# A change to a kernel

A Trainium2 kernel in Tile. Each change is traced through the code before it is run; then its result is given, and at the end why.

## The inputs

From the reference program:

~~~python
D_MODEL = 2048
BATCH = 1
SEQ = 256
DEPTH = 1
CHUNK = 64
N_META = 16
D_MIX = D_MODEL
D_POOL = D_MIX // 2
POOL_WINDOWS = (2, 4, 8, 16)
N_POOL_GROUPS = len(POOL_WINDOWS)
POOL_GROUP = D_POOL // N_POOL_GROUPS
D_ATT = D_MIX - D_POOL
HEAD_DIM = 128
N_HEADS = D_ATT // HEAD_DIM
D_IN = D_POOL + 3 * D_ATT + N_HEADS
D_FF = ((8 * D_MODEL // 3 + 255) // 256) * 256
Q_BLOCK = 128
EPS = 1e-6
kernel_name = "hymba_pool_fox_macaron_block"
_drawn_inputs = setup_inputs
def setup_inputs(seed: int = 0) -> dict:
    key = jax.random.key(seed)
    ks = jax.random.split(key, 20)
    f32 = jnp.float32
    def nrm(k, shape, s):
        return jax.random.normal(k, shape, f32) * s
    def gain(k, shape):
        return 1.0 + 0.05 * jax.random.normal(k, shape, f32)
    return {
        "x": jax.random.normal(ks[0], (BATCH, SEQ, D_MODEL), f32),
        "meta_tokens": nrm(ks[1], (N_META, D_MODEL), 1.0),
        "ffn1_norm": gain(ks[2], (DEPTH, D_MODEL)),
        "ffn1_w_gate": nrm(ks[3], (DEPTH, D_MODEL, D_FF), D_MODEL ** -0.5),
        "ffn1_w_up": nrm(ks[4], (DEPTH, D_MODEL, D_FF), D_MODEL ** -0.5),
        "ffn1_w_down": nrm(ks[5], (DEPTH, D_FF, D_MODEL), D_FF ** -0.5),
        "mix_norm": gain(ks[6], (DEPTH, D_MODEL)),
        "w_in": nrm(ks[7], (DEPTH, D_MODEL, D_IN), D_MODEL ** -0.5),
        "b_forget": jax.random.uniform(ks[8], (DEPTH, N_HEADS), f32, minval=1.0, maxval=5.0),
        "q_norm": gain(ks[9], (DEPTH, HEAD_DIM)),
        "k_norm": gain(ks[10], (DEPTH, HEAD_DIM)),
        "pool_w": nrm(ks[11], (DEPTH, N_POOL_GROUPS, POOL_GROUP, POOL_GROUP), POOL_GROUP ** -0.5),
        "pool_scale": 1.0 + 0.1 * jax.random.normal(ks[12], (DEPTH, D_POOL), f32),
        "w_out": nrm(ks[13], (DEPTH, D_MIX, D_MODEL), D_MIX ** -0.5),
        "ffn2_norm": gain(ks[14], (DEPTH, D_MODEL)),
        "ffn2_w_gate": nrm(ks[15], (DEPTH, D_MODEL, D_FF), D_MODEL ** -0.5),
        "ffn2_w_up": nrm(ks[16], (DEPTH, D_MODEL, D_FF), D_MODEL ** -0.5),
        "ffn2_w_down": nrm(ks[17], (DEPTH, D_FF, D_MODEL), D_FF ** -0.5),
    }
def setup_inputs(seed=0):
    import zlib
    import numpy as np
    out = dict(_drawn_inputs(seed))
    spreads = {}
    factors = {'q_norm': 6.121, 'k_norm': 6.045, 'ffn2_norm': 3.357}
    for name, (base, spread) in spreads.items():
        noise = np.random.default_rng([zlib.crc32(name.encode()), seed]).standard_normal(out[name].shape)
        drawn = base * np.exp(spread * noise) if base else spread * noise
        out[name] = __import__('jax').numpy.asarray(drawn.astype(out[name].dtype))
    for name, factor in factors.items():
        out[name] = (out[name] * factor).astype(out[name].dtype)
    return out
~~~

## The kernel

This version passes the check below. Parts that the changes do not touch are left out, as marked.

~~~python
from contextlib import ExitStack
import concourse.bass as bass
import concourse.tile as tile
from concourse import mybir
from concourse._compat import with_exitstack
from concourse.masks import make_causal_mask, make_identity
F32 = mybir.dt.float32
F32R = mybir.dt.float32r
BF16 = mybir.dt.bfloat16
AF = mybir.ActivationFunctionType
ALU = mybir.AluOpType
P = 128
D = 2048
ND = D // P
FF = 5632
NF = FF // P
META = 16
SEQ = 256
L = META + SEQ
NH = 8
EPS = 1e-6
HALF = 8
KHALVES = ((0, HALF), (HALF, ND))
THIRDS = ((0, 16), (16, 32), (32, 44))
WINDOWS = (2, 4, 8, 16)
G1, GM, G2, GQ, GK, PSC, BF = 0, 16, 32, 48, 49, 50, 58
NPAR = 64
GLO = 32
@with_exitstack
def hymba_block(ctx: ExitStack, tc: tile.TileContext, t, out: bass.AP):
    nc = tc.nc
    const = ctx.enter_context(tc.tile_pool(name="const", bufs=1))
# ... lines 33 to 47 stand in the diff
    nc.vector.memset(zero, 0.0)
    zero = zero.bitcast(BF16)
    warm = ps_a("warm")
    for _ in range(9):
        nc.tensor.matmul(warm, zero[:, :P], zero[:, :512], start=True, stop=True)
    ones = tmp.tile([P, L], F32, tag="eb", name="one")[:, :P]
    nc.vector.memset(ones, 1.0)
    onesr = const.tile([P, P], F32R, tag="onesr", name="onesr")
    nc.vector.tensor_copy(onesr, ones)
    ident = const.tile([P, P], F32, tag="ident", name="ident")
    make_identity(nc, ident)
    identb = const.tile([P, P], BF16, tag="identb", name="identb")
    make_identity(nc, identb)
# ... lines 61 to 67 stand in the diff
        nc.sync.dma_start(
# ... lines 69 to 75 stand in the diff
            nc.vector.tensor_tensor(out=lo, in0=src, in1=hi.bitcast(F32), op=ALU.subtract)
        else:
            nc.scalar.activation(hi, src, AF.Copy, scale=scale)
            nc.vector.scalar_tensor_tensor(
                out=lo, in0=src, scalar=scale, in1=hi.bitcast(F32), op0=ALU.mult, op1=ALU.subtract
            )
        return x
    class Norm:
        def __init__(self, name, off):
            self.name, self.off, self.n, self.acc = name, off, L - off, None
            self.R = tmp1.tile([P, L], F32, tag="R", name=f"R_{name}")[:, : self.n]
        def add(self, i):
            sq = tmp.tile([P, L], F32, tag="sq", name=f"sq_{self.name}{i}")[:, : self.n]
            if self.acc is None:
                self.acc = tmp1.tile([P, L], F32, tag="acc", name=f"acc_{self.name}")[:, : self.n]
                nc.scalar.activation(self.acc, h[i][:, self.off :], AF.Square)
            else:
                nc.scalar.activation(sq, h[i][:, self.off :], AF.Square)
                nc.vector.tensor_add(self.acc, self.acc, sq)
        def finish(self):
            ps = ps_b(f"ps_{self.name}")[:, : self.n]
            nc.tensor.matmul(ps, onesr.bitcast(F32), self.acc, start=True, stop=True)
            v = tmp1.tile([P, L], F32, tag="nv", name=f"v_{self.name}")[:, : self.n]
            nc.vector.tensor_scalar(v, ps, 1.0 / D, EPS, op0=ALU.mult, op1=ALU.add)
            rsqrt(self.R, v, self.n, self.name)
    def rsqrt(out_, v, n, name):
        y = tmp1.tile([P, 2 * L], F32, tag="ry", name=f"ry_{name}")[:, :n]
        s = tmp1.tile([P, 2 * L], F32, tag="rs", name=f"rs_{name}")[:, :n]
        nc.scalar.activation(y, v, AF.Ln)
        nc.scalar.activation(y, y, AF.Exp, scale=-0.5)
        nc.vector.tensor_mul(s, y, y)
# ... lines 107 to 116 stand in the diff
        if n != SEQ or not apart:
            nc.tensor.matmul(ps[:, :n], wh, x[:, 0, :], start=first, stop=False)
            nc.tensor.matmul(ps[:, :n], wh, x[:, 1, :], start=False, stop=False)
            nc.tensor.matmul(ps[:, :n], wl, x[:, 0, :], start=False, stop=last)
            return
        if last:
            nc.tensor.matmul(ps[:, SEQ:], wl, x[:, 0, :], start=False, stop=False)
        nc.tensor.matmul(
            ps.rearrange("p (a n) -> p a n", a=2), wh, x, start=first, stop=last
        )
        if not last:
            nc.tensor.matmul(ps[:, SEQ:], wl, x[:, 0, :], start=False, stop=False)
    def halves(ps, n, apart):
        return [ps[:, :SEQ], ps[:, SEQ:]] if apart else [ps[:, :n]]
    def total(ps, n, name):
        if n != SEQ:
            return ps[:, :n]
        s = tmp.tile([P, L], F32, tag="pw", name=name)[:, :SEQ]
        nc.vector.tensor_reduce(
# ... lines 136 to 181 stand in the diff
        def gate_up(js, pieces, before):
            pss = {}
            def start():
                for j in js:
                    pss[j, 0], pss[j, 1] = ps_a(f"{name}g{j}"), ps_b(f"{name}u{j}")
            C(start)
            for k0, k1 in pieces:
                C(lambda k0=k0, k1=k1: before(k0, k1))
                for j in js:
                    for w in range(2):
                        def mul(whl, j=j, w=w, k0=k0, k1=k1):
                            for k in range(k0, k1):
                                mm3(pss[j, w], whl, x[k], k - k0, k == 0, k == ND - 1)
                        hf = k0 // HALF
                        W(wgu[j, w, hf, :, k0 - hf * HALF : k1 - hf * HALF, :], k1 - k0, mul)
            def evac():
                for j in js:
                    a = tmp.tile([P, L], F32, tag="ea", name=f"{name}a{j}")[:, :T]
                    b = tmp.tile([P, L], F32, tag="eb", name=f"{name}b{j}")[:, :T]
                    nc.vector.tensor_mul(a, total(pss[j, 0], T, f"{name}ta{j}"), norm.R)
                    nc.scalar.activation(a, a, AF.Silu)
                    nc.vector.tensor_mul(b, total(pss[j, 1], T, f"{name}tb{j}"), norm.R)
                    nc.vector.tensor_mul(b, b, a)
                    g[j] = split(b, T, f"g{j % 16}", name=f"{name}s{j}")
            return evac
        def down(d, third):
            f0, f1 = THIRDS[third]
            pss = {}
            apart = T == SEQ and (third, d) != (len(THIRDS) - 1, ND - 1)
            for s in range(f0, f1, HALF):
                nk = min(HALF, f1 - s)
                def mul(whl, s=s, nk=nk):
                    if s == f0:
                        pss[0] = ps_a(f"{name}d{third}_{d}")
                    for k in range(s, s + nk):
                        mm3(pss[0], whl, g[k], k - s, k == f0, k == f1 - 1, apart)
                W(wd[s // HALF, d, :, :nk, :], nk, mul)
            def evac():
                for part in halves(pss[0], T, apart):
                    nc.vector.scalar_tensor_tensor(
                        out=h[d][:, off:], in0=part, scalar=0.5, in1=h[d][:, off:],
                        op0=ALU.mult, op1=ALU.add,
                    )
                if third == len(THIRDS) - 1:
                    after(d)
            C(evac)
        for third, (f0, f1) in enumerate(THIRDS):
            held = []
            j = f0
            while j < f1:
                if first and j == 0:
                    held.append(gate_up((0, 1), FIRST, first[0]))
                    held.append(gate_up((2,), KHALVES, first[1]))
                    j = 3
                else:
                    held.append(gate_up((j,), KHALVES, lambda k0, k1: None))
                    j += 1
                if len(held) > 1 or j == 1:
                    C(norm.finish)
                for evac in held:
                    C(evac)
                held = []
            for d in range(ND):
                down(d, third)
    x1 = {}
    norm1 = Norm("n1", 0)
    def prep1(k0, k1):
        for k in range(k0, k1):
            x1[k] = split(h[k], L, f"x{k}", scale=par[:, G1 + k : G1 + k + 1], name=f"x1_{k}")
    def add1(k0, k1):
        for k in range(k0, k1):
            norm1.add(k)
    x2 = {}
    nm = {}
    def after1(d):
        if d == 0:
            nm["mix"] = Norm("nm", 0)
        nm["mix"].add(d)
        x2[d] = split(h[d], L, f"x{d}", scale=par[:, GM + d : GM + d + 1], name=f"x2_{d}")
    ffn("f1", t["wgu1"], t["wd1"], x1, norm1, 0, after1, (prep1, add1))
    cu = {}
    heads = [dict() for _ in range(NH)]
    mix = {}
    def in_tile(j, evac, off=0):
        pss = {}
        for hf in range(2):
            def mul(whl, hf=hf):
                if hf == 0:
                    pss[0] = ps_a(f"z{j}")
                for k in range(HALF):
                    kk = hf * HALF + k
                    mm3(pss[0], whl, x2[kk][:, :, off:], k, kk == 0, kk == ND - 1)
            W(t["win"][j, hf], HALF, mul)
        C(lambda: evac(total(pss[0], L - off, f"zt{j}")))
    def gates_tile(evac):
        pss = {}
        for hf in range(2):
            def mul(whl, hf=hf):
                if hf == 0:
                    pss[0] = ps_a("zf")
                for k in range(HALF):
                    kk = hf * HALF + k
                    for part in range(2):
                        nc.tensor.matmul(
# ... lines 286 to 292 stand in the diff
    p3 = tmp1.tile([P, SEQ], F32R, tag="p3", name="p3")
    def prepare():
        one = tmp.tile([P, L], F32, tag="sq", name="one2")
        nil = tmp.tile([P, L], F32, tag="sq", name="nil")
        nc.gpsimd.memset(one, 1.0)
        nc.gpsimd.memset(nil, 0.0)
        for pl in range(2):
            nc.scalar.copy(cu["k"][:, pl, :], one)
        for x in v3s + [p3]:
# ... lines 302 to 308 stand in the diff
        cu["q"][hd] = q
        for a, n in ((2, 0), (3, 1)):
            nc.gpsimd.dma_start(
                out=q[r + a : r + a + 1, :], in_=cu["c"][n][hd : hd + 1, META:]
            )
    def forget(ps):
        R = nm["mix"].R
        x, e, d, p = (
            tmp.tile([P, L], F32, tag=n, name=f"f_{n}")[:NH, :] for n in ("pz", "pz", "pm", "pm")
        )
        nc.scalar.copy(x, ps[GLO : GLO + NH, :])
        nc.vector.tensor_add(x, ps[:NH, :], x)
        nc.vector.tensor_mul(x, x, R[:NH, :])
        nc.vector.tensor_scalar_add(x, x, par[:NH, BF : BF + 1])
        nc.scalar.activation(e, x, AF.Abs)
        nc.scalar.activation(e, e, AF.Exp, scale=-1.0)
        nc.vector.tensor_scalar_add(d, e, 2.0)
        nc.vector.reciprocal(d, d)
        nc.vector.tensor_mul(e, e, d)
# ... lines 328 to 330 left out
        for c in (15, 13, 11, 9, 7, 5, 3):
            if c == 9:
                yield
            nc.vector.scalar_tensor_tensor(
                out=p, in0=p, scalar=1.0 / c, in1=d, op0=ALU.add, op1=ALU.mult
            )
        nc.vector.scalar_tensor_tensor(out=p, in0=p, scalar=1.0, in1=e, op0=ALU.add, op1=ALU.mult)
        yield
        nc.vector.tensor_scalar_min(x, x, 0.0)
        nc.vector.scalar_tensor_tensor(out=x, in0=p, scalar=-2.0, in1=x, op0=ALU.mult, op1=ALU.add)
        nc.vector.memset(p, 1.0)
        nc.vector.tensor_tensor_scan(
            out=d, data0=p, data1=x, initial=0.0, op0=ALU.mult, op1=ALU.add
        )
        yield
        c = [
            pool.tile([P, L], F32R, tag=tag, name=f"c{n}")[:NH, :]
            for n, (pool, tag) in enumerate(((tmp1, "cq0"), (tmp1, "cq1"), (tmp, "pr"), (tmp, "sq")))
        ]
        nc.scalar.copy(c[0], d)
        nc.vector.tensor_tensor(out=c[1], in0=d, in1=c[0].bitcast(F32), op=ALU.subtract)
        nc.scalar.activation(c[2], d, AF.Copy, scale=-1.0)
        nc.vector.scalar_tensor_tensor(
            out=c[3], in0=d, scalar=-1.0, in1=c[2].bitcast(F32), op0=ALU.mult, op1=ALU.subtract
# ... lines 355 to 359 left out
    M3 = 3 * META
    def thrice(src, tag, lo, name):
        x = tmp.tile([P, 2, M3], F32R, tag=tag, name=name)[:, : src.shape[1], :]
        hi = [i for i in range(3) if i != lo]
        for i in hi:
            nc.scalar.copy(x[:, :, i * META : (i + 1) * META], src)
        nc.vector.tensor_tensor(
            out=x[:, :, lo * META : (lo + 1) * META], in0=src,
            in1=x[:, :, hi[0] * META : (hi[0] + 1) * META].bitcast(F32), op=ALU.subtract,
        )
        return x
    def evac_kqv(hd, what):
        def f(ps):
            H = heads[hd]
            R = nm["mix"].R
            o = META if what == "q" else 0
            z = tmp.tile([P, L], F32, tag=f"z{what}", name=f"z{what}{hd}")[:, o:]
            nc.vector.tensor_mul(z, ps, R[:, o:])
            H[what] = z
            if what == "v":
                H["vm"] = thrice(z[:, None, :META], "vm", 1, f"vm{hd}")
            else:
                if "sq" not in H:
                    H["sq"] = tmp1.tile([P, 2 * L], F32, tag="nvkq", name=f"sqkq{hd}")
                part = slice(0, L) if what == "k" else slice(L, L + SEQ)
                nc.scalar.activation(H["sq"][:, part], z, AF.Square)
        return f
    gqs = const.tile([P, 1], F32, tag="gqs", name="gqs")
    nc.vector.tensor_scalar_mul(gqs, par[:, GQ : GQ + 1], 1.0 / (P ** 0.5))
    def st_sq(hd):
        H = heads[hd]
        n = L + SEQ
        sq = H["sq"][:, :n]
        sh, sl = (tmp1.tile([P, 2 * L], F32R, tag=f"sq{w}", name=f"sq{w}{hd}")[:, :n] for w in "hl")
        nc.scalar.copy(sh, sq)
        nc.vector.tensor_tensor(out=sl, in0=sq, in1=sh.bitcast(F32), op=ALU.subtract)
        H["sq"] = sh, sl
    def st_norm(hd):
        H = heads[hd]
# ... lines 399 to 423 left out
    def st_vt(hd):
        H = heads[hd]
        v = H["v"]
        vm = H["vm"]
        ps = ps_b(f"vt{hd}")
# ... lines 429 to 438 left out
    SW = P + META + L
    def st_qk(hd):
        H = heads[hd]
        ps = ps_b(f"s{hd}")
        for q0, q1, nk, s0 in QB:
# ... lines 444 to 452 left out
        pr = tmp.tile([P, SW], F32, tag="pr", name=f"pr{hd}")
        st = tmp.tile([P, 8], F32, tag="st", name=f"st{hd}")
        for b, (q0, q1, nk, s0) in enumerate(QB):
# ... lines 456 to 460 left out
        for b, (q0, q1, nk, s0) in enumerate(QB):
# ... lines 462 to 467 left out
    def st_pt(hd):
        H = heads[hd]
        pr = H["pr"]
# ... lines 471 to 476 left out
        nc.tensor.transpose(ps1[:, P : 2 * P], pr[:, b + META : b + META + P], ident)
        nc.tensor.transpose(ps1[:, 2 * P : 3 * P], pr[:, b + META + P : b + L], ident)
        pt1 = tmp1.tile([P, P], F32, tag="pt1", name=f"pt1_{hd}")
        nc.scalar.copy(p3[:M3, :], ps0[:M3, : 2 * P])
        pt0 = pair(tmp1, ps1[:, : 2 * P], "pt0", f"pt0_{hd}")
        nc.vector.tensor_copy(pt1, ps1[:, 2 * P : 3 * P])
        H["pt"] = pt0, pt1
    def st_pv(hd):
        H = heads[hd]
        pt0, pt1 = H["pt"]
        vt0, vt1, v3 = H["vt"]
        ps = ps_b(f"o{hd}")[:, :SEQ]
        nc.tensor.matmul(ps, v3, p3, start=True, stop=False)
# ... lines 490 to 492 left out
        mix[NH + hd] = split(ps, SEQ, f"g{NH + hd}", name=f"mix{NH + hd}")
    pooled = {}
    def evac_pool(c):
        def f(ps):
            R = nm["mix"].R
            w = WINDOWS[c // 2]
            off = META - w
            n = L - off
            p0 = tmp.tile([P, L], F32, tag="pz", name=f"pz{c}")[:, :n]
            nc.vector.tensor_mul(p0, ps, R[:, off:])
            s, step = p0, 1
            while step < w:
                s2 = tmp.tile([P, L], F32, tag="pw", name=f"pw{c}_{step}")[:, :n]
                a = 2 * step - 1
                nc.vector.tensor_add(s2[:, a:], s[:, a:], s[:, a - step : n - step])
                s, step = s2, 2 * step
            m = tmp.tile([P, SEQ], F32, tag="pm", name=f"pm{c}")
            nc.vector.scalar_tensor_tensor(
                out=m, in0=s[:, w:], scalar=1.0 / w, in1=p0[:, w:], op0=ALU.mult, op1=ALU.subtract
            )
            pooled[c] = split(m, SEQ, f"pl{c % 4}", name=f"pl{c}")
        return f
    def pool_mix(half):
        def mul(whl):
            for gi in range(2):
                gr = 2 * half + gi
                for dt in range(2):
                    ps = ps_b(f"pmx{gr}_{dt}")
                    for ct in range(2):
                        mm3(ps, whl, pooled[2 * gr + ct], gi * 4 + ct * 2 + dt, ct == 0, ct == 1, apart=False)
                    d = 2 * gr + dt
                    mix[d] = split(ps[:, :SEQ], SEQ, f"g{d}", scale=par[:, PSC + d : PSC + d + 1], name=f"mix{d}")
        return mul
    at = {}
    def later(slot, fn, *a):
        at.setdefault(slot, []).append(lambda: fn(*a))
    for hd in range(NH):
# ... lines 530 to 538 left out
    def gates_evac(ps):
        nm["mix"].finish()
        cu["steps"] = forget(ps)
        next(cu["steps"])
    gates_tile(gates_evac)
    order = []
    for hd in range(NH):
        order += [(16 + hd, evac_kqv(hd, "k")), (8 + hd, evac_kqv(hd, "q")), (24 + hd, evac_kqv(hd, "v"))]
    order += [(c, evac_pool(c)) for c in range(6)]
    tail = [(c, evac_pool(c)) for c in (6, 7)]
    def first_token(j):
        return META - WINDOWS[j // 2] if j < 8 else META if j < 16 else 0
    for n, (j, ev) in enumerate(order):
        in_tile(j, ev, first_token(j))
        if n == 1:
            C(prepare)
        if n < 4:
            C(lambda: next(cu["steps"], None))
        for fn in at.get(n, ()):
            C(fn)
    W(t["pw"][0], HALF, pool_mix(0))
    for j, ev in tail:
        in_tile(j, ev, first_token(j))
    for s in sorted(at):
# ... lines 563 to 570 stand in the diff
                wps[d] = ps_a(f"wo{d}")
            for k in range(HALF):
# ... lines 573 to 588 stand in the diff
    out_half(1, 0)
    out_half(0, 1)
    out_evac(0)
    out_half(1, 1)
    out_evac(1)
    for d in range(2, ND):
# ... lines 595 to 610 stand in the diff
    return w.reshape(k // P // HALF, HALF, P, n // P, P).transpose(3, 0, 2, 1, 4)
def kernel(**inputs):
    import numpy as np
    import concourse.bacc as bacc
    from concourse.bass_utils import run_bass_kernel_spmd
    f = {k: np.asarray(v) for k, v in inputs.items()}
# ... lines 617 to 628 stand in the diff
    arrays["win"] = _tiles(win)
    arrays["wout"] = _tiles(f["w_out"][0])[:, ::-1]
    pw = f["pool_w"][0].reshape(2, 2, 2, P, 2, P)
    arrays["pw"] = pw.transpose(0, 3, 1, 2, 4, 5).reshape(2, P, HALF, P)
    par = np.zeros((P, NPAR), np.float32)
    for c, n in ((G1, "ffn1_norm"), (GM, "mix_norm"), (G2, "ffn2_norm")):
        par[:, c : c + ND] = f[n][0].reshape(ND, P).T
    par[:, GQ] = f["q_norm"][0]
    par[:, GK] = f["k_norm"][0]
    par[:, PSC : PSC + 8] = f["pool_scale"][0].reshape(8, P).T
    par[:NH, BF] = f["b_forget"][0]
    arrays["par"] = par
    nc = bacc.Bacc("TRN2", target_bir_lowering=False, num_devices=1)
    ins, t = {}, {}
    for n, a in arrays.items():
# ... lines 644 to 652 stand in the diff
~~~

## The check

Each version is built for the chip and then run in the instruction-level simulator with its race detector on. The run must end, and the outputs must be finite and agree with the reference within bounds. A version can fail by a data race, a semaphore race, a deadlock, NaN or inf, wrong values, a read of memory that it has not written, or a refusal by the build. The simulator fills memory that was never written with NaN and refuses most reads of bytes that still belong to an earlier tile. Tile gives a tile its slot at its first write; tiles of one tag take their slots in the order in which the code first writes them, while other ready work may be reordered; a deadlock over slots is found when the kernel is built. The race detector takes semaphore waits and drains, with what follows from them, as order. Queue order serves between TensorE's matmuls and transposes, except in the row-tile case below; on another engine it does not order a compute instruction's write after an earlier compute instruction's read, whatever the distance. It also counts as data races, when nothing orders them, two engines on one PSUM bank and 32-partition quadrant, reads included; two matmuls from different row tiles of one tiling mode into one bank and quadrant; and two Pool instructions in which different Q7 cores both read or both write the same 16 partitions, the cores being counted from each operand's start partition. A wait on an engine's compute instruction covers its earlier compute instructions. Most reads of SBUF or PSUM bytes last written under another tensor's name are refused, padding included.

## Change 1, to the kernel above

~~~diff
--- before.py
+++ after.py
@@ -33,15 +33,25 @@
     rawp = ctx.enter_context(tc.tile_pool(name="rawp", bufs=6))
     hip = ctx.enter_context(tc.tile_pool(name="hip", bufs=4))
     lop = ctx.enter_context(tc.tile_pool(name="lop", bufs=4))
-    actp = ctx.enter_context(tc.tile_pool(name="actp", bufs=1))
-    tmp = ctx.enter_context(tc.tile_pool(name="tmp", bufs=2))
-    tmp1 = ctx.enter_context(tc.tile_pool(name="tmp1", bufs=1))
-    psa = ctx.enter_context(tc.tile_pool(name="psa", bufs=4, space=bass.MemoryType.PSUM))
-    psb = ctx.enter_context(tc.tile_pool(name="psb", bufs=4, space=bass.MemoryType.PSUM))
+    hsp = ctx.enter_context(tc.tile_pool(name="hsp", bufs=1, side="right"))
+    first_x, first_g, first_t = (ctx.enter_context(ExitStack()) for _ in range(3))
+    xp = first_x.enter_context(tc.tile_pool(name="xp", bufs=1, side="right"))
+    gp = first_g.enter_context(tc.tile_pool(name="gp", bufs=1))
+    tmp = first_t.enter_context(tc.tile_pool(name="tmp", bufs=2))
+    tmp1 = first_t.enter_context(tc.tile_pool(name="tmp1", bufs=1))
+    psa = first_t.enter_context(tc.tile_pool(name="psa", bufs=4, space=bass.MemoryType.PSUM))
+    psb = first_t.enter_context(tc.tile_pool(name="psb", bufs=4, space=bass.MemoryType.PSUM))
+    later_pools = {}
+    def late_pool(key, **kw):
+        later_pools[key] = ctx.enter_context(
+            tc.tile_pool(name=key, reuse_waits="tile", **kw)
+        )
+    def ps_q(name):
+        return later_pools["psq"].tile([P, 512], F32, tag="q", name=name)
     def ps_a(name):
-        return psa.tile([P, 512], F32, tag="a", name=name)
+        return ps_q(name) if "psq" in later_pools else psa.tile([P, 512], F32, tag="a", name=name)
     def ps_b(name):
-        return psb.tile([P, 512], F32, tag="b", name=name)
+        return ps_q(name) if "psq" in later_pools else psb.tile([P, 512], F32, tag="b", name=name)
     par = const.tile([P, NPAR], F32, tag="par", name="par")
     nc.sync.dma_start(out=par, in_=t["par"])
     zero = tmp.tile([P, L], F32, tag="ea", name="zero")
@@ -61,7 +71,7 @@
     maskb = const.tile([P, P], BF16, tag="maskb", name="maskb")
     make_causal_mask(nc, maskb, mask_val=-1e30)
     nc.scalar.preload_act_table_set("natural_log_exp_and_others")
-    hs = [const.tile([P, 4, L], F32, tag=f"h{q}", name=f"h{q}") for q in range(4)]
+    hs = [hsp.tile([P, 4, L], F32, tag=f"h{q}", name=f"h{q}") for q in range(4)]
     h = [hs[k // 4][:, k % 4, :] for k in range(ND)]
     FIRST = ((0, 2), (2, 4), (4, 6), (6, 8), (8, 12), (12, 16))
     def load_h(k0, k1):
@@ -69,7 +79,7 @@
             out=hs[k0 // 4][:, k0 % 4 : k0 % 4 + k1 - k0, :], in_=t["h0"][:, k0:k1, :]
         )
     def split(src, n, tag, scale=None, name=""):
-        x = actp.tile([P, 2, L], F32R, tag=tag, name=name)[:, :, :n]
+        x = (xp if tag[0] == "x" else gp).tile([P, 2, L], F32R, tag=tag, name=name)[:, :, :n]
         hi, lo = x[:, 0, :], x[:, 1, :]
         if scale is None:
             nc.scalar.copy(hi, src)
@@ -107,10 +117,10 @@
         nc.vector.scalar_tensor_tensor(out=s, in0=s, scalar=-0.5, in1=v, op0=ALU.mult, op1=ALU.mult)
         nc.vector.scalar_tensor_tensor(out=out_, in0=s, scalar=1.5, in1=y, op0=ALU.add, op1=ALU.mult)
     items = []
-    def W(src, nk, fn, gates=False):
-        items.append(("w", src, nk, fn, gates))
+    def W(src, nk, fn, split=None, ahead=2):
+        items.append(("w", src, nk, fn, split or split_w, ahead))
     def C(fn):
-        items.append(("c", None, 0, fn, False))
+        items.append(("c", None, 0, fn, None, 0))
     def mm3(ps, whl, x, k, first, last, apart=True):
         wh, wl = whl[0][:, k, :], whl[1][:, k, :]
         n = x.shape[-1]
@@ -136,46 +146,53 @@
             out=s, in_=ps.rearrange("p (a n) -> p n a", a=2), axis=mybir.AxisListType.X, op=ALU.add
         )
         return s
+    def split_w(raw, name):
+        nk = raw.shape[1]
+        hi = hip.tile([P, HALF, P], F32R, tag="hi", name=f"hi{name}")[:, :nk, :]
+        nc.scalar.copy(hi, raw)
+        lo = lop.tile([P, HALF, P], F32R, tag="lo", name=f"lo{name}")[:, :nk, :]
+        nc.vector.tensor_tensor(out=lo, in0=raw, in1=hi.bitcast(F32), op=ALU.subtract)
+        return hi, lo
+    def split_gates(raw, name):
+        hi = hip.tile([P, HALF, P], F32R, tag="hi", name=f"hi{name}")
+        nc.scalar.copy(hi, raw)
+        src, dst = raw[:, :, GLO : GLO + NH], hi[:, :, GLO : GLO + NH]
+        nc.vector.tensor_tensor(out=dst, in0=src, in1=dst.bitcast(F32), op=ALU.subtract)
+        return hi, None
     def run(items):
-        DMA_AHEAD, SPLIT_AHEAD = 5, 2
+        DMA_AHEAD = 5
         ws = [i for i, it in enumerate(items) if it[0] == "w"]
+        loads, count = [], 0
+        for i in ws:
+            count += items[i][1] is not None
+            loads.append(count)
         raws, splits = {}, {}
         st = {"d": 0, "s": 0}
         def do_dma():
             n = st["d"]
-            _, src, nk, _, _ = items[ws[n]]
+            _, src, nk, _, _, _ = items[ws[n]]
             if n % 4 == 0 and n < 4 * len(FIRST):
                 load_h(*FIRST[n // 4])
-            raw = rawp.tile([P, HALF, P], F32, tag="raw", name=f"raw{n}")[:, :nk, :]
-            nc.sync.dma_start(out=raw, in_=src)
-            raws[n] = raw
+            if src is not None:
+                raw = rawp.tile([P, HALF, P], F32, tag="raw", name=f"raw{n}")[:, :nk, :]
+                nc.sync.dma_start(out=raw, in_=src)
+                raws[n] = raw
             st["d"] += 1
         def do_split():
             n = st["s"]
-            _, _, nk, _, gates = items[ws[n]]
-            raw = raws.pop(n)
-            hi = hip.tile([P, HALF, P], F32R, tag="hi", name=f"hi{n}")[:, :nk, :]
-            nc.scalar.copy(hi, raw)
-            if gates:
-                lo = None
-                src, dst = raw[:, :, GLO : GLO + NH], hi[:, :, GLO : GLO + NH]
-                nc.vector.tensor_tensor(out=dst, in0=src, in1=dst.bitcast(F32), op=ALU.subtract)
-            else:
-                lo = lop.tile([P, HALF, P], F32R, tag="lo", name=f"lo{n}")[:, :nk, :]
-                nc.vector.tensor_tensor(out=lo, in0=raw, in1=hi.bitcast(F32), op=ALU.subtract)
-            splits[n] = (hi, lo)
+            splits[n] = items[ws[n]][4](raws.pop(n, None), n)
             st["s"] += 1
         n = 0
-        for kind, _, _, fn, _ in items:
-            while st["d"] < min(n + 1 + DMA_AHEAD, len(ws)):
+        for kind, _, _, fn, _, ahead in items:
+            while st["d"] < len(ws) and loads[st["d"]] - loads[n] <= DMA_AHEAD:
                 do_dma()
             if kind == "c":
                 fn()
                 continue
-            while st["s"] < min(n + 1 + SPLIT_AHEAD, len(ws)):
+            while st["s"] < min(n + 1 + ahead, len(ws)):
                 do_split()
             fn(splits.pop(n))
-            n += 1
+            n = min(n + 1, len(ws) - 1)
     def ffn(name, wgu, wd, x, norm, off, after, first=()):
         T = L - off
         g = {}
@@ -286,7 +303,7 @@
                             pss[0][:, :L], whl[0][:, k, :], x2[kk][:, part, :],
                             start=kk + part == 0, stop=kk == ND - 1 and part == 1,
                         )
-            W(t["win"][32, hf], HALF, mul, gates=True)
+            W(t["win"][32, hf], HALF, mul, split_gates)
         C(lambda: evac(pss[0][:, :L]))
     cu["k"] = tmp1.tile([P, 2, L], F32R, tag="cuk", name="cuk")
     v3s = [tmp1.tile([P, P], F32R, tag=f"v3_{i}", name=f"v3_{i}") for i in range(2)]
@@ -302,7 +319,7 @@
             nc.scalar.copy(x, nil[:, : x.shape[-1]])
     def st_cuq(hd):
         r = 32 * (hd % 4)
-        q = actp.tile([P, 2, L], F32R, tag=f"g{NH + hd}", name=f"cuq{hd}")[:, 0, :SEQ]
+        q = gp.tile([P, 2, L], F32R, tag=f"g{NH + hd}", name=f"cuq{hd}")[:, 0, :SEQ]
         one = onesr.bitcast(F32)[:, :1]
         nc.scalar.activation(q, one.to_broadcast([P, SEQ]), AF.Copy, scale=0.0)
         nc.scalar.copy(q[r : r + 2, :], one[r : r + 2, :].to_broadcast([2, SEQ]))
@@ -563,8 +580,46 @@
         if s >= len(order):
             for fn in at[s]:
                 C(fn)
-    x3 = {}
+    def kinds(n):
+        return ["S" if i in (2, 4, 6) and i < n - 1 else "P" for i in range(n)]
+    def operands(src, kind, base, ext, name):
+        m = 4 if kind == "S" else 2
+        b = base.rearrange("p s (a n) -> p s a n", a=4)
+        nc.scalar.copy(b[:, 0], src)
+        nc.vector.tensor_tensor(out=b[:, 1], in0=src, in1=b[:, 0].bitcast(F32), op=ALU.subtract)
+        s = later_pools["x3p"].tile([P, 4, P], F32, tag="t2", name=f"s{name}")[:, :m, :]
+        if kind == "S":
+            nc.vector.tensor_sub(s[:, :2], src[:, :2], src[:, 1:4:2])
+            nc.vector.tensor_sub(s[:, 2], src[:, 0], s[:, 1])
+            nc.vector.tensor_sub(s[:, 3], src[:, 2], s[:, 2])
+        else:
+            nc.vector.tensor_sub(s, src[:, 0:4:2], src[:, 1:4:2])
+        nc.scalar.copy(ext[:, 0], s)
+        nc.vector.tensor_tensor(out=ext[:, 1], in0=s, in1=ext[:, 0].bitcast(F32), op=ALU.subtract)
+    class Side:
+        def __init__(self, pool, key, n):
+            self.pool, self.key, self.kinds = pool, key, kinds(n)
+            self.base, self.ext = {}, {}
+        def alloc(self, u, name):
+            pool = later_pools[self.pool]
+            m = 4 if self.kinds[u] == "S" else 2
+            self.base[u] = pool.tile([P, 2, 4 * P], F32R, tag=f"{self.key}b{u}", name=f"{name}b{u}")
+            self.ext[u] = pool.tile([P, 2, m, P], F32R, tag=f"{self.key}e{u}", name=f"{name}e{u}")
+        def block(self, u, which):
+            where = {"A11": 0, "A21": 1, "A12": 2, "A22": 3}
+            if which in where:
+                x = self.base[u].rearrange("p s (a n) -> p s a n", a=4)[:, :, where[which]]
+            else:
+                x = self.ext[u][:, :, {"W3": 0, "W1": 1, "W2": 2, "W4": 3, "D1": 0, "D2": 1}[which]]
+            return x[:, 0], x[:, 1]
     wps = {}
+    def swap():
+        first_x.close()
+        first_t.close()
+        late_pool("x3p", bufs=1, side="right")
+        late_pool("psq", bufs=8, space=bass.MemoryType.PSUM)
+    C(swap)
+    side3 = Side("x3p", "x", ND // 2)
     def out_half(d, hf):
         def mul(whl):
             if hf == 0:
@@ -573,16 +628,29 @@
                 src = mix[NH + k] if hf == 0 else mix[k]
                 mm3(wps[d], whl, src, k, hf == 0 and k == 0, hf == 1 and k == HALF - 1)
         W(t["wout"][d, hf], HALF, mul)
+    f2n = {}
     def out_evac(d):
         def f():
+            x3p = later_pools["x3p"]
             for part in halves(wps[d], SEQ, True):
                 nc.vector.tensor_add(h[d][:, META:], part, h[d][:, META:])
             if d == 0:
-                nm["f2"] = Norm("n2", META)
-            nm["f2"].add(d)
-            x3[d] = split(
-                h[d][:, META:], SEQ, f"x{d}", scale=par[:, G2 + d : G2 + d + 1], name=f"x3_{d}"
-            )
+                f2n["acc"] = x3p.tile([P, SEQ], F32, tag="acc2", name="acc_n2")
+                nc.scalar.activation(f2n["acc"], h[d][:, META:], AF.Square)
+            else:
+                sq = x3p.tile([P, SEQ], F32, tag="sq2", name=f"sq_n2{d}")
+                nc.scalar.activation(sq, h[d][:, META:], AF.Square)
+                nc.vector.tensor_add(f2n["acc"], f2n["acc"], sq)
+            u = d // 2
+            if d % 2 == 0:
+                f2n["a"] = x3p.tile([P, 4, P], F32, tag="t1", name=f"a3_{u}")
+                side3.alloc(u, "x3")
+            nc.scalar.activation(
+                f2n["a"][:, d % 2 * 2 : d % 2 * 2 + 2, :].rearrange("p a n -> p (a n)"),
+                h[d][:, META:], AF.Copy, scale=par[:, G2 + d : G2 + d + 1],
+            )
+            if d % 2 == 1:
+                operands(f2n["a"], side3.kinds[u], side3.base[u], side3.ext[u], f"3_{u}")
         C(f)
     out_half(0, 0)
     W(t["pw"][1], HALF, pool_mix(1))
@@ -595,16 +663,215 @@
         out_half(d, 0)
         out_half(d, 1)
         out_evac(d)
-    class Late:
-        @property
-        def R(self):
-            return nm["f2"].R
-        def finish(self):
-            nm["f2"].finish()
-    def after2(d):
-        eng = nc.gpsimd if d < ND - 2 else nc.sync
-        eng.dma_start(out=out[d], in_=h[d][:, META:])
-    ffn("f2", t["wgu2"], t["wd2"], x3, Late(), META, after2)
+    def swap2():
+        first_g.close()
+        late_pool("f2", bufs=1)
+    C(swap2)
+    NB = 512
+    rt = const.tile([P, 8], F32, tag="rt", name="rt")
+    def finish2():
+        f2 = later_pools["f2"]
+        v, y, s = (f2.tile([P, 2], F32, tag=f"n{i}", name=f"n2_{i}") for i in range(3))
+        for i in range(2):
+            ps = ps_q(f"ps_n2{i}")[:, :2]
+            nc.tensor.matmul(
+                ps, f2n["acc"][:, i * P : (i + 1) * P], onesr.bitcast(F32)[:, :2], start=True, stop=True
+            )
+            nc.vector.tensor_scalar(v[:, i : i + 1], ps[:, :1], 1.0 / D, EPS, op0=ALU.mult, op1=ALU.add)
+        nc.scalar.activation(y, v, AF.Ln)
+        nc.scalar.activation(y, y, AF.Exp, scale=-0.5)
+        nc.vector.tensor_mul(s, y, y)
+        nc.vector.scalar_tensor_tensor(out=s, in0=s, scalar=-0.5, in1=v, op0=ALU.mult, op1=ALU.mult)
+        nc.vector.scalar_tensor_tensor(out=rt[:, :2], in0=s, scalar=1.5, in1=y, op0=ALU.add, op1=ALU.mult)
+        nc.vector.tensor_scalar_mul(rt[:, 2:4], rt[:, :2], 0.5)
+    PLAN = {"P": ((2, "A11", 0, 0), (4, "A21", 0, 0), (5, "A21", 0, 1), (3, "D1", 0, 1),
+                  (2, "A12", 1, 0), (4, "A22", 1, 0), (5, "A22", 1, 1), (3, "D2", 1, 1)),
+            "S": ((1, "A11", 0, 0), (2, "A12", 1, 0), (3, "W4", 1, 1), (5, "W1", 2, 0),
+                  (7, "W3", 2, 1), (6, "W2", 3, 0), (4, "A22", 3, 1))}
+    def halfcols(x):
+        return x.rearrange("p a n -> p (a n)").rearrange("p (m c) -> p m c", m=2)
+    def group(name, side, src, evac, between):
+        Q = {}
+        units = side.kinds
+        seq = [(u, n) for u, kd in enumerate(units) for n in range(len(PLAN[kd]))]
+        ends = {}
+        for u, n in seq:
+            q = PLAN[units[u]][n][0]
+            ends.setdefault(q, [(u, n), None])[1] = (u, n)
+        def product(u, n, hl):
+            q, a, _, m = PLAN[units[u]][n]
+            first, last = (ends[q][i] == (u, n) for i in range(2))
+            if first:
+                Q[q] = ps_q(f"{name}q{q}")
+            ah, al = side.block(u, a)
+            bh, bl = (x[:, m, :] for x in hl)
+            nc.tensor.matmul(Q[q], ah, bh, start=first, stop=False)
+            nc.tensor.matmul(Q[q], ah, bl, start=False, stop=False)
+            nc.tensor.matmul(Q[q], al, bh, start=False, stop=last)
+            if last and q in evac:
+                evac[q](Q)
+        for u, kd in enumerate(units):
+            raw = {}
+            def first_block(r, n, raw=raw):
+                raw[0] = halfcols(r)
+                hi, lo = (
+                    later_pools["f2"].tile([P, 1, NB], F32R, tag=f"b{i}", name=f"{name}b{i}_{n}") for i in range(2)
+                )
+                nc.scalar.copy(hi[:, 0], raw[0][:, 0])
+                nc.vector.tensor_tensor(
+                    out=lo[:, 0], in0=raw[0][:, 0], in1=hi[:, 0].bitcast(F32), op=ALU.subtract
+                )
+                return hi, lo
+            def sums(r, n, raw=raw, i=0):
+                def tile_(k):
+                    return later_pools["f2"].tile([P, HALF, P], F32, tag=f"T{k}", name=f"{name}T{k}_{n}")
+                if i == 0:
+                    raw[1] = halfcols(r)
+                    raw["T0"] = tile_(0)
+                    T = halfcols(raw["T0"])
+                    nc.vector.tensor_add(T[:, 0], raw[0][:, 0], raw[0][:, 1])
+                    nc.vector.tensor_add(T[:, 1], raw[0][:, 1], raw[1][:, 1])
+                    return split_w(r, n)
+                if i == 1:
+                    raw["T1"] = tile_(1)
+                    T = halfcols(raw["T1"])
+                    nc.vector.tensor_add(T[:, 0], halfcols(raw["T0"])[:, 1], raw[0][:, 0])
+                    nc.vector.tensor_add(T[:, 1], T[:, 0], raw[1][:, 0])
+                    return split_w(raw["T0"], n)
+                return split_w(raw["T1"], n)
+            steps = range(2) if kd == "P" else range(4)
+            for st in steps:
+                def mul(whl, u=u, kd=kd, st=st):
+                    hl = [x if x.shape[1] == 1 else halfcols(x) for x in whl]
+                    for n, pr in enumerate(PLAN[kd]):
+                        if pr[2] == st:
+                            product(u, n, hl)
+                split = None
+                if kd == "S":
+                    split = first_block if st == 0 else (
+                        lambda r, n, f=sums, i=st - 1: f(r, n, i=i)
+                    )
+                W(src(u, st) if st < 2 else None, HALF, mul, split, ahead=3)
+            for fn in between.get(u, ()):
+                C(fn)
+    def ht(d, i):
+        return hs[d].rearrange("p a n -> p (a n)")[:, i * NB : (i + 1) * NB]
+    def turn(d):
+        def f():
+            for i in range(2):
+                ps = f2n[d, i] = ps_q(f"turn{d}_{i}")
+                for k in range(4):
+                    nc.tensor.transpose(
+                        ps[:, k * P : (k + 1) * P], hs[d][:, k, META + i * P : META + (i + 1) * P], ident
+                    )
+            for i in range(2):
+                nc.scalar.copy(ht(d, i), f2n[d, i])
+        return f
+    def f2t(shape, tag, name, pool="f2"):
+        return later_pools[pool].tile(shape, F32, tag=tag, name=name)
+    def gate_up_evac(j, store):
+        E = {}
+        def after7(Q):
+            E["u"] = f2t([P, NB], "t1", f"gu{j}", "x3p")
+            E["v"] = f2t([P, 4, P], "t2", f"gv{j}", "x3p").rearrange("p a n -> p (a n)")
+        def after6(Q):
+            after7(Q)
+            nc.vector.tensor_sub(E["u"], Q[6], Q[1])
+            nc.vector.tensor_sub(E["v"], E["u"], Q[7])
+        def gate(i, out, a, b, op):
+            store[i] = f2t([P, NB], f"a{i}", f"ga{j}_{i}")
+            nc.vector.tensor_tensor(out=store[i], in0=a, in1=b, op=op)
+            nc.scalar.activation(store[i], store[i], AF.Silu, scale=rt[:, i : i + 1])
+        def up(i, c):
+            nc.vector.scalar_tensor_tensor(
+                out=store[i], in0=c, scalar=rt[:, 2 + i : 3 + i], in1=store[i], op0=ALU.mult, op1=ALU.mult
+            )
+        def after2(Q):
+            gate(0, None, Q[1], Q[2], ALU.add)
+        def after4(Q):
+            gate(1, None, Q[4], E["v"], ALU.subtract)
+        def after5(Q):
+            nc.vector.tensor_add(E["v"], E["v"], Q[5])
+            nc.vector.tensor_add(E["u"], E["u"], Q[5])
+            up(1, E["v"])
+        def after3(Q):
+            nc.vector.tensor_add(E["u"], E["u"], Q[3])
+            up(0, E["u"])
+        return {6: after6, 2: after2, 4: after4, 5: after5, 3: after3}
+    def down_evac(m, done):
+        E = {}
+        a, b = 2 * m, 2 * m + 1
+        def add(d, i, x, op=ALU.add):
+            nc.vector.tensor_tensor(out=ht(d, i), in0=ht(d, i), in1=x, op=op)
+        def after6(Q):
+            E["u"] = f2t([P, NB], "t1", f"du{m}", "x3p")
+            nc.vector.tensor_sub(E["u"], Q[6], Q[1])
+            add(a, 0, Q[1])
+            add(b, 0, E["u"])
+            nc.vector.tensor_sub(E["u"], E["u"], Q[7])
+            add(a, 1, E["u"], ALU.subtract)
+            add(b, 1, E["u"])
+        def after2(Q):
+            add(a, 0, Q[2])
+            done(a, 0)
+        def after4(Q):
+            add(a, 1, Q[4])
+            done(a, 1)
+        def after5(Q):
+            add(b, 1, Q[5])
+            done(b, 1)
+            add(b, 0, Q[5])
+        def after3(Q):
+            add(b, 0, Q[3])
+            done(b, 0)
+        return {6: after6, 2: after2, 4: after4, 5: after5, 3: after3}
+    def tokens_off(side, u, i, store):
+        def f():
+            ps = ps_q(f"gt{side.key}{u}")
+            for k in range(2):
+                for tk in range(2):
+                    c = (2 * i + k) * P
+                    nc.tensor.transpose(
+                        ps[:, (2 * k + tk) * P : (2 * k + tk + 1) * P], store[tk][:, c : c + P], ident
+                    )
+            side.alloc(u, "g")
+            operands(
+                ps.rearrange("p (a n) -> p a n", a=4), side.kinds[u], side.base[u], side.ext[u], f"g{u}"
+            )
+        return f
+    def f2_stage():
+        waiting = []
+        first = True
+        j0 = 0
+        for third, nj in enumerate((4, 4, 3)):
+            side = Side("f2", "g", 2 * nj)
+            for j in range(j0, j0 + nj):
+                between = {}
+                if first:
+                    between[0] = [finish2]
+                    first = False
+                elif j <= 4:
+                    between[1] = [turn(j - 1)]
+                for i, fn in enumerate(waiting):
+                    between.setdefault(2 + i, []).append(fn)
+                store = {}
+                group(
+                    f"f2_{j}", side3, lambda u, k, j=j: t["wgu2"][j, u, k],
+                    gate_up_evac(j, store), between,
+                )
+                waiting = [tokens_off(side, 2 * (j - j0) + i, i, store) for i in range(2)]
+            for m in range(2):
+                between = {2 + i: [fn] for i, fn in enumerate(waiting)}
+                waiting = []
+                def done(d, i, third=third):
+                    if third == 2:
+                        nc.sync.dma_start(out=out[i, :, d * NB : (d + 1) * NB], in_=ht(d, i))
+                group(
+                    f"d2_{third}{m}", side, lambda u, k, m=m, j0=j0: t["wd2"][m, 2 * j0 + u, k],
+                    down_evac(m, done), between,
+                )
+            j0 += nj
+    f2_stage()
     run(items)
 def _tiles(w):
     k, n = w.shape
@@ -617,12 +884,15 @@
     arrays = {}
     h0 = np.concatenate([f["meta_tokens"], f["x"][0]], axis=0)
     arrays["h0"] = h0.T.reshape(ND, P, L).transpose(1, 0, 2)
-    for i, n in ((1, "ffn1"), (2, "ffn2")):
-        gu = [_tiles(f[f"{n}_w_{w}"][0]) for w in ("gate", "up")]
-        arrays[f"wgu{i}"] = np.stack(gu, axis=1)
-        wd = f[f"{n}_w_down"][0]
-        wd = np.concatenate([wd, np.zeros((4 * P, D), wd.dtype)], axis=0)
-        arrays[f"wd{i}"] = wd.reshape(6, HALF, P, ND, P).transpose(0, 3, 2, 1, 4)
+    gu = [_tiles(f[f"ffn1_w_{w}"][0]) for w in ("gate", "up")]
+    arrays["wgu1"] = np.stack(gu, axis=1)
+    wd = f["ffn1_w_down"][0]
+    wd = np.concatenate([wd, np.zeros((4 * P, D), wd.dtype)], axis=0)
+    arrays["wd1"] = wd.reshape(6, HALF, P, ND, P).transpose(0, 3, 2, 1, 4)
+    gu = [f[f"ffn2_w_{w}"][0].reshape(ND // 2, 2, P, FF // 512, 512) for w in ("gate", "up")]
+    arrays["wgu2"] = np.stack(gu, axis=4).transpose(3, 0, 1, 2, 4, 5).reshape(FF // 512, ND // 2, 2, P, HALF, P)
+    wd = f["ffn2_w_down"][0].reshape(NF // 2, 2, P, 2, 1024)
+    arrays["wd2"] = wd.transpose(3, 0, 1, 2, 4).reshape(2, NF // 2, 2, P, HALF, P)
     win = f["w_in"][0]
     wf, z = win[:, -NH:], np.zeros((D, GLO - NH), win.dtype)
     win = np.concatenate([win, z, wf, np.zeros((D, P - GLO - NH), win.dtype)], axis=1)
@@ -644,9 +914,9 @@
         a = np.ascontiguousarray(a)
         ins[f"in_{n}"] = a
         t[n] = nc.dram_tensor(f"in_{n}", a.shape, F32, kind="ExternalInput").ap()
-    out = nc.dram_tensor("out_0", (ND, P, SEQ), F32, kind="ExternalOutput").ap()
+    out = nc.dram_tensor("out_0", (2, P, D), F32, kind="ExternalOutput").ap()
     with tile.TileContext(nc) as tc:
         hymba_block(tc, t, out)
     r = run_bass_kernel_spmd(nc, [ins], core_ids=[0])
     o = r.results[0]["out_0"]
-    return np.ascontiguousarray(o.reshape(D, SEQ).T)[None]
+    return np.ascontiguousarray(o.reshape(SEQ, D))[None]
~~~

### Trace

1. The diff, in order.
   - Pools: `hs` moves to `hsp` on the right; `actp` becomes `xp` and `gp`; `tmp`, `tmp1`, `psa`, `psb` join `first_t`; `ps_q` holds 8 banks once `psq` exists.
   - `split` and `st_cuq` pick `xp` or `gp`; `W` gains a splitter and `ahead`; `split_w` and `split_gates` move out of `run`; `run` counts loads, and a step may have no load.
   - `operands`, `Side`, `swap`, `out_evac`: x3 becomes `base`/`ext` tiles in `x3p`.
   - `finish2`, `PLAN`, `group`, `turn`, the evacuations, `tokens_off`, `f2_stage`: ffn2 becomes a seven-product scheme with tokens on the output partitions.
   - Host: `wgu2`, `wd2` and the output layout change.

2. Pool closing. `swap` ends `xp`, `tmp`, `tmp1` and both PSUM pools. What runs later? `W(t["pw"][1], HALF, pool_mix(1))` comes after it and uses `ps_b` (now `psq`), `pooled` and `mix` (both `gp`) and `par` (const). `total`, which needs `tmp`, is not called by it. `swap2` closes `gp` after the last `out_evac`, when `mix` is spent. Closed.

3. Space after `swap2`, in bytes per partition.
   - Left: raw 24576, hi 16384, lo 16384, const about 1856 from the printed tiles.
   - `f2`: b0/b1 4096, T0/T1 8192, a0/a1 4096, the g base tiles 8 × 4096 = 32768, the g ext tiles 3 × 4096 + 5 × 2048 = 22528, n0 to n2 96; total 71776.
   - Right: h 17408; `x3p` 6144 + 32768 + 22528 = 61440.
   - Sum: 59200 + 71776 + 78848 = 209824, against about 208 KiB (about 212,800). It fits by about 3,000, unless const tiles on left-out lines exceed that.

4. Steps in `run`. In an S unit, `raw[0]` is read until the split of step 3. Its load L is overwritten by load L+6, issued once `loads[n]` reaches L+1, at the unit's step 1. At step 0, `ahead=3` had already issued the splits through step 3, so the readers precede the new writer in the code. `hip` holds 4 for the current step and three ahead. Steps without a load pop `None` and use `raw["T0"]` or `raw["T1"]`, written by earlier splits. Closed.

5. Banks. Unit 0 opens Q2, Q4, Q5, Q3; unit 2 opens Q1, Q7, Q6: seven in all. `turn` takes two after unit 1, with four open, making six. `tokens_off` takes one after units 2 and 3, making eight. Q1, Q7 and Q6 finish at unit 6, and `kinds` makes the last unit P. Slots come from a free pool, so no cycle is visible. Each Q owns its bank, so `start` clears no other sum.

6. Algebra. Write A as a, b, c, d and B as e, f, g, h. `operands` gives W3 = a−c, W1 = c−d, W2 = a−c+d, W4 = b−W2. The T sums are e+f, f+h, e+f+h, e+f+g+h.
   - u = Q6−Q1 and v = u−Q7 = (d−c)e + d(f+h).
   - v+Q5 = cf+dh; Q4−v = ce+dg; u+Q5+Q3 = af+bh; Q1+Q2 = ae+bg. All four are right.
   - The P unit adds ae+bg to Q2, ce+dg to Q4, cf+dh to Q5, and the difference of the two right-hand blocks to Q3, which agrees.
   - The host arrays match: `wgu2` puts gate at m=0 and up at m=1; `wd2` gives halves of 512 columns. The factor 0.5 sits in `rt[:, 2:4]`.

7. Operand legality. `nc.vector.tensor_sub(E["u"], Q[6], Q[1])` reads two PSUM tensors. So does `gate(0, None, Q[1], Q[2], ALU.add)`, and so do the subtractions in `operands` that take `src` for both inputs, when `src` is the bank from `tokens_off`. The Trainium skill's PSUM page says that VectorE takes at most one tensor input from PSUM and that a second is read as zeros with no error. Then u would be Q6 alone and the gate Q1 alone: finite and wrong. Whether the builder refuses this or the simulator computes it fully cannot be told from the printed lines.

8. The residual. `ht(d, i)` is the flat view of `hs[d]`, columns `i*512` to `(i+1)*512`. Until `turn(d)` runs, those bytes hold features on partitions and 272 tokens per row. `turn` transposes `hs[d][:, k, META + i*P ...]` into two banks and copies both back, after which row p is a token. Within `turn`, all eight transposes are traced before either copy, so its own overwrite is ordered.

9. Does each `turn(d)` precede the first `add(d, ...)`? Run `f2_stage`.
   - Third 0 has `nj = 4`, so j is 0, 1, 2, 3. j=0 takes `between[0] = [finish2]`; j=1 takes `turn(0)`; j=2 `turn(1)`; j=3 `turn(2)`.
   - Next, still in third 0, `for m in range(2)` issues the down groups. m=0 adds into d=0 and 1, both turned. m=1 has a=2 and b=3: `add(b, 0, E["u"])`, `add(b, 1, E["u"])`, then Q5 and Q3 into `ht(3, 0)` and `ht(3, 1)`.
   - `elif j <= 4` yields `turn(3)` only at j=4, the first trip of third 1, after those adds.

10. Could another order save it? `C` and `W` append to `items` in this order and `run` walks them in order. The adds and the transposes touch the same tile `hs[3]`, so tracked dependencies keep the adds first. No other `turn` call exists, and `waiting` carries only `tokens_off`.

11. The effect. Third 0's contribution for output columns 1536 to 2047, laid out by token, is added to flat columns 0 to 1023 of a tile laid out by feature. There flat column 0 is META token 0 of k=0, and column 272 starts k=1. `turn(3)` then transposes the mixture from META on, so the contribution lands at other tokens and features, and what falls on META columns is lost. Thirds 1 and 2 add correctly afterwards. Third 0 holds 2048 of 5632 hidden units, so the error in those columns is of the size of that branch, and `ffn2_norm` is scaled by 3.357. All bytes of `hs[3]` were written by load and carry its name, so nothing is NaN or refused.

12. Remaining places. `store[i]` is rewritten at the end of group j+1, after `tokens_off` read it at units 2 and 3. The g units 6 and 7 (or 4 and 5 in the last third) are made after down units 2 and 3, before use. Stores leave on `done` after the last add to each block; b at i=0 has Q3 added before `done(b, 0)`.

13. Weighing. The late `turn(3)` corrupts a quarter of the output columns on every schedule, whatever becomes of the two PSUM inputs. Those inputs point to wrong values as well, with a build refusal as the alternative. No race, slot cycle or unwritten read was found. The forecast is finite but wrong output.

Verdict before the run: it gives wrong values (chance of passing: 3 in 100).

### Result

The version was refused by the build.

~~~text
AssertionError: tensor_tensor: in0 and in1 cannot both be in PSUM; an instruction reads at most one non-scalar input from PSUM (copy one to SBUF first)
  line 194, in run: fn(splits.pop(n))
  line 748, in mul: product(u, n, hl)
  line 712, in product: evac[q](Q)
  line 779, in after6: nc.vector.tensor_sub(E["u"], Q[6], Q[1])
~~~

## Trying a fix

Step 7 found this fault: in0 is Q[6] and in1 is Q[1] in the gate's after6. The down side's after6, gate 0 and operands under tokens_off repeat it; each needs one operand staged in SBUF. Step 9's late turn(3) is mended as well.

~~~diff
--- before.py
+++ after.py
@@ -777,9 +777,11 @@
         def after6(Q):
             after7(Q)
-            nc.vector.tensor_sub(E["u"], Q[6], Q[1])
+            nc.vector.tensor_copy(E["u"], Q[1])
+            nc.vector.tensor_sub(E["u"], Q[6], E["u"])
             nc.vector.tensor_sub(E["v"], E["u"], Q[7])
         def gate(i, out, a, b, op):
             store[i] = f2t([P, NB], f"a{i}", f"ga{j}_{i}")
-            nc.vector.tensor_tensor(out=store[i], in0=a, in1=b, op=op)
+            nc.vector.tensor_copy(store[i], a)
+            nc.vector.tensor_tensor(out=store[i], in0=store[i], in1=b, op=op)
             nc.scalar.activation(store[i], store[i], AF.Silu, scale=rt[:, i : i + 1])
         def up(i, c):
@@ -806,5 +808,6 @@
         def after6(Q):
             E["u"] = f2t([P, NB], "t1", f"du{m}", "x3p")
-            nc.vector.tensor_sub(E["u"], Q[6], Q[1])
+            nc.vector.tensor_copy(E["u"], Q[1])
+            nc.vector.tensor_sub(E["u"], Q[6], E["u"])
             add(a, 0, Q[1])
             add(b, 0, E["u"])
@@ -836,7 +839,7 @@
                     )
             side.alloc(u, "g")
-            operands(
-                ps.rearrange("p (a n) -> p a n", a=4), side.kinds[u], side.base[u], side.ext[u], f"g{u}"
-            )
+            src = f2t([P, 4, P], "t1", f"gs{side.key}{u}", "x3p")
+            nc.scalar.copy(src, ps.rearrange("p (a n) -> p a n", a=4))
+            operands(src, side.kinds[u], side.base[u], side.ext[u], f"g{u}")
         return f
     def f2_stage():
@@ -851,6 +854,6 @@
                     between[0] = [finish2]
                     first = False
-                elif j <= 4:
-                    between[1] = [turn(j - 1)]
+                if j < 4:
+                    between[1] = [turn(j)]
                 for i, fn in enumerate(waiting):
                     between.setdefault(2 + i, []).append(fn)
~~~

Each two-tensor VectorE instruction now has at most one PSUM input, and turn(0) to turn(3) precede the down groups. Tag t1 gains a user after units 2 and 3, before after6 at unit 6 or 4 and after the previous group's last read, so its single slot closes no cycle. No space or bank is added. What remains open is the margin of about 3,000 bytes, which left-out const tiles could exceed, and the rounding of the seven-product sums. A pass is likelier than not. Chance of passing: 71 in 100.

The patched version passed the check.

The build accepts every staged operand and the check passes, so no second fault remained for it to report; the patched version was not run on a chip. The patch cures the fault and keeps the seven-product scheme. Its copy in `gate` also stages `Q[4]`, which already had its partner `E["v"]` in SBUF, so a copy in `after2` alone would do. No run tested the `turn` hunk alone.

## Why change 1 failed

The rule, in the message and on the Trainium skill's PSUM page, is that a VectorE instruction may take at most one tensor input from PSUM. Before the change ffn2 kept it: `total` reduces one bank in one `tensor_reduce`, and its `down` pairs a bank with `h` in SBUF. The new scheme combines whole accumulators with each other.

The second fault, which no run showed, has its own rule: a tile changed to a new layout in place must be turned before the first instruction that reads or writes by the new layout. Tracked dependencies keep the order in which the code issues the accesses; they do not repair that order.

On a chip. The build refuses this version, so no program exists and nothing reaches a chip.

The trace in hindsight. Step 7 quoted the very line and rule, but left the outcome open by closing with "Whether the builder refuses this or the simulator computes it fully cannot be told". The check lists "a refusal by the build" among the ways to fail, and both operands are visibly `ps_q` tiles. Step 13 then ranked a wrong value first, although a refusal while building comes before any run. Step 7 also did not weigh that the page's "no error" describes the silicon, which does not bear on what the builder refuses.

Step 5 says Q1, Q7 and Q6 finish at unit 6; in the last third's down groups, with six units, they finish at unit 4. Step 4 says that `raw[0]` is read until the split of step 3; its last read is in the split of step 2 (`i == 1` in `sums`), since step 3 splits only `raw["T1"]`, and the order that step 4 concludes still holds.

The second fault, in steps 9 to 11, is sound by the code, though the refused build never got as far as a run. The patched version lacks it, since it issues `turn(j)` for j below 4.

To carry over. When a change gives a VectorE instruction two tensor inputs or moves one of them, check where each tensor input lives: two in PSUM break the page's rule, and a refusal at build outranks any wrong value found later in the run.
